# A change to a kernel

A Trainium2 kernel in raw Bass. Each change is traced through the code before it is run; then its result is given, and at the end why.

## The inputs

From the reference program:

~~~python
D_MODEL = 2048
BATCH = 1
SEQ = 256
DEPTH = 1
CHUNK = 64
Q_BLOCK = 128
ROPE_THETA = 10000.0
EPS = 1e-6
MIX_WIDTH = D_MODEL
HEAD_DIM = 128
A_WIDTH = MIX_WIDTH // 2
B_WIDTH = MIX_WIDTH - A_WIDTH
A_HEADS = A_WIDTH // HEAD_DIM
B_HEADS = B_WIDTH // HEAD_DIM
IDX_HEADS = 16
IDX_DIM = 64
TOPK_MAX = 256
SPLITS = (A_WIDTH, A_WIDTH, A_WIDTH, A_WIDTH, IDX_HEADS * IDX_DIM, IDX_DIM, IDX_HEADS,
          B_WIDTH, B_WIDTH, B_WIDTH, B_WIDTH)
N_IN = sum(SPLITS)
GRID_W = 64
N_Q_HEADS = 8
N_KV_HEADS = 2
Q_PER_KV = N_Q_HEADS // N_KV_HEADS
ATTN_W = N_Q_HEADS * HEAD_DIM
KV_W = N_KV_HEADS * HEAD_DIM
HYENA_W = D_MODEL - ATTN_W
HYENA_GROUPS = 8
HYENA_ORDER = 2
SHORT_TAPS = 3
FILTER_EMB = 33
FILTER_HIDDEN = 64
DECAY_TARGET = 1e-2
FAST_DECAY_PCT = 0.3
SLOW_DECAY_PCT = 1.5
IN_W = (HYENA_ORDER + 1) * HYENA_W + ATTN_W + 2 * KV_W + 2 * D_MODEL
D_FF = -(-8 * D_MODEL // (3 * 256)) * 256
_drawn_inputs = setup_inputs
def setup_inputs(seed=0):
    out = dict(first_inputs(seed))
    for name, value in second_inputs(seed + 1).items():
        if name != "x":
            out[name + "_2"] = value
    return out
def setup_inputs(seed=0):
    import zlib
    import numpy as np
    out = dict(_drawn_inputs(seed))
    spreads = {}
    factors = {'ada_b': 3.035,
     'norm_g': 7.099,
     'q_norm_g': 8.0,
     'k_norm_g': 8.0,
     'idx_k_norm_g': 8.0,
     'hgrn_lb_logits': 8.0,
     'hgrn_norm_g': 26.101,
     'b_gate_2': 64.0,
     'hy_conv_b_2': 51.432,
     'flt_b1_2': 64.0,
     'flt_b2_2': 64.0,
     'flt_b3_2': 64.0,
     'flt_freq_2': 64.0,
     'q_norm_g_2': 46.018,
     'k_norm_g_2': 37.933,
     'mix_norm_g_2': 3.631,
     'flt_w1_2': 8.0,
     'flt_w2_2': 8.0,
     'flt_w3_2': 8.0,
     'flt_w4_2': 8.0,
     'ffn_norm_g_2': 8.0}
    for name, (base, spread) in spreads.items():
        noise = np.random.default_rng([zlib.crc32(name.encode()), seed]).standard_normal(out[name].shape)
        drawn = base * np.exp(spread * noise) if base else spread * noise
        out[name] = jnp.asarray(drawn.astype(out[name].dtype))
    for name, factor in factors.items():
        out[name] = (out[name] * factor).astype(out[name].dtype)
    return out
~~~

## The kernel

This version passes the check below. Parts that the changes do not touch are left out, as marked.

~~~python
import math
from contextlib import ExitStack
import numpy as np
import concourse.bass as bass
from concourse import mybir
from concourse.alu_op_type import AluOpType as ALU
F32 = mybir.dt.float32
F32R = mybir.dt.float32r
I32 = mybir.dt.int32
ACT = mybir.ActivationFunctionType
AX = mybir.AxisListType
P = 128
SEQ = 256
TT = SEQ // P
D = 2048
KT = D // P
# ... lines 17 to 19 left out
A_W = 1024
NH = A_W // HD
IDX_H, IDX_D = 16, 64
TOPK = min(256, SEQ // 4)
A_Q, A_K, A_V, A_G, I_Q = (i * A_W for i in range(5))
I_K = 5 * A_W
I_W = I_K + IDX_D
R_Q = I_W + IDX_H
R_F, R_I, R_G = R_Q + A_W, R_Q + 2 * A_W, R_Q + 3 * A_W
N_IN = R_G + A_W
# ... lines 30 to 34 left out
N_IN2 = B_G + 2 * D
# ... lines 36 to 39 left out
GW = 512
CK = 4
RING = 4
HT = 2
PARTS = CK // HT
HRING = 4
# ... lines 46 to 49 left out
N_ADA = 3 * D // GW
# ... lines 51 to 60 left out
GROUPS_IN = ([(R_F + GW * q, GW) for q in range(2)] + [(R_Q + GW * q, GW) for q in range(2)]
             + [(R_I + GW * q, GW) for q in range(2)] + [(I_Q + GW + IQ_W, IQ_W), (I_Q + GW, IQ_W), (I_Q, GW)]
# ... lines 63 to 65 left out
F_AT = 19
# ... lines 67 to 79 left out
GROUPS_I2 = ([(HY * p + GW * q, GW) for p in (2, 1, 0) for q in range(2)] + [(B_Q + GW * q, GW) for q in range(3)]
             + [(B_G + GW * q, GW) for q in range(2 * D // GW)])
# ... lines 82 to 132 left out
            pass
        self.over = True
def build(nc, a, out):
    Gemm.chunks = Gemm.groups_before = 0
    ctx = ExitStack()
    with ctx:
        def sem(name):
            return ctx.enter_context(nc.semaphore(name))
        def sb(name, shape, dt=F32, stack=ctx):
            return stack.enter_context(nc.sbuf_tensor(name, shape, dt))
        st = ExitStack()
        qaT = sb("qaT", [P, NH, SEQ], F32, st)
        kaT = sb("kaT", [P, NH, SEQ], F32, st)
        st.close()
        st = ExitStack()
        qT1 = sb("qT1", [P, NH, SEQ], F32, st)
        kT1 = sb("kT1", [P, NH, SEQ], F32, st)
        st.close()
        x_res = sb("x_res", [P, TT, D])
        ident = sb("ident", [P, P])
        ones = sb("ones", [P, P])
        cols = sb("cols", [P, 2 * P])
        mod_cols = sb("mod_cols", [P, 2 * KT])
        g_col = sb("g_col", [P, KT])
# ... lines 157 to 163 stand in the diff
        nm = sb("nm", [P, 16])
        rs = sb("rs", [P, 16])
        iw = sb("iw", [P, TT, IDX_H])
        hn = sb("hn", [P, 8])
        ho = sb("ho", [P, TT, NH])
        rr = sb("rr", [P, 2, TT])
        inv_f = sb("inv_f", [P, 96])
        pos_i = sb("pos_i", [P, TT], I32)
        pos_f = sb("pos_f", [P, TT])
        w23 = sb("w23", [P, 2, P])
        h3T = sb("h3T", [P, P])
        w1T = sb("w1T", [P, 3, 36])
        f_cols = sb("f_cols", [P, 4])
        xtmp = sb("xtmp", [P, 4, SEQ])
        st = ExitStack()
        w_hi = sb("w_hi", [P, HRING, HT, GW], F32R, st)
        sn_rope = sb("sn_rope", [P, 5, 2 * TT * 96], F32, st)
        st.close()
        st = ExitStack()
        sb("recurrence_below", [P, HRING * HT * GW], F32, st)
        qbT = sb("qbT", [P, NH, SEQ], F32, st)
# ... lines 185 to 190 stand in the diff
        qiT = sb("qiT", [P, IDX_H // 2, SEQ], F32, st)
        kiT = sb("kiT", [P, SEQ], F32, st)
        rp1 = sb("rp1", [P, TT, P], F32, st)
        sc_i = sb("sc_i", [P, TT, SEQ], F32, st)
        turns = sb("turns", [P, 2, 2, TT, HD], F32, st)
        st.close()
        st = ExitStack()
        sb("weights_below", [P, HRING * HT * GW], F32, st)
        sc_pT1 = sb("sc_pT1", [P, 4, TT, P], F32, st)
        st.close()
        st = ExitStack()
        sb("attention_below", [P, HRING * HT * GW], F32, st)
        sc_s = sb("sc_s", [P, 4, SEQ], F32, st)
        sc_p = sb("sc_p", [P, 4, SEQ], F32, st)
        sc_pT = sb("sc_pT", [P, 4, TT, P], F32, st)
        st.close()
        st = ExitStack()
        sb("taps_below", [P, HRING * HT * GW], F32, st)
        hf = sb("hf", [P, TT, HY], F32, st)
        hb = sb("hb", [P, TT, HY], F32, st)
        st.close()
        ring_end = ctx.enter_context(nc.sbuf_tensor("ring_room", [P, 2 * HRING * HT * GW], F32))
        st = ExitStack()
        h_hi = sb("h_hi", [P, KT, SEQ], F32R, st)
        h_lo = sb("h_lo", [P, KT, SEQ], F32R, st)
        st.close()
        st = ExitStack()
        mod_rows = sb("mod_rows", [P, 2, GW], F32, st)
        st.close()
        h_room = ctx.enter_context(nc.sbuf_tensor("h_room", [P, 2 * KT * SEQ], F32))
        st = ExitStack()
        raw = sb("raw", [P, RING, CK, GW], F32, st)
        st.close()
        raw_lo = sb("raw_lo", [P, RING, CK, GW], F32R)
        st = ExitStack()
        sb("hbuf_below", [P, TT, D], F32, st)
        rows_a = sb("rows_a", [P, P], F32, st)
        rows_b = sb("rows_b", [P, P], F32, st)
        w1_rows = sb("w1_rows", [EMB, P], F32, st)
        st.close()
        st = ExitStack()
        proj = sb("proj", [P, TT, N_IN], F32, st)
        trig = sb("trig", [P, 2, TT, 96], F32, st)
        gains = sb("gains", [P, 4, HD], F32, st)
        st.close()
        gate_raw = [proj[:, c, A_Q:A_Q + CK * GW].rearrange("p (k n) -> p k n", k=CK) for c in range(2)]
        lb, lb_tmp = proj[:, :, I_Q:I_Q + A_W], xtmp[:].rearrange("p a n -> p (a n)")
        kc = proj[:, :, R_F:R_F + A_W]
        lf = ka = proj[:, :, A_G:A_G + A_W]
        qa = proj[:, :, R_G:R_G + A_W]
        decays = [proj[:, q // 2, A_V + (q % 2) * GW:A_V + (q % 2) * GW + GW] for q in range(4)]
        sq_junk = proj[:, 1, R_I + 2 * HD:R_I + 3 * HD]
        z_k = [proj[:, 0, R_F:R_F + 9 * P].rearrange("p (q k n) -> p q k n", q=3, k=FK),
               proj[:, 1, R_F:R_F + 9 * P].rearrange("p (q k n) -> p q k n", q=3, k=FK)]
        f_tmp = proj[:, 0, R_F + 9 * P:R_F + 16 * P].rearrange("p (q n) -> p q n", q=7)
        sc_r = proj[:, 0, I_Q:I_Q + A_W].rearrange("p (a n) -> p a n", a=4)
        sc_w = proj[:, 1, I_Q:I_Q + TT * SEQ].rearrange("p (t n) -> p t n", t=TT)
        top8 = proj[:, 1, I_Q + TT * SEQ:I_Q + TT * SEQ + 8 * TT].rearrange("p (t n) -> p t n", t=TT)
        sc_s1 = sc_r
# ... lines 250 to 255 stand in the diff
        st = ExitStack()
        proj2 = sb("proj2", [P, TT, N_IN2], F32, st)
        ax = sb("ax", [P, 2, TT, HD // 2], F32, st)
        gains2 = sb("gains2", [P, 2, HD], F32, st)
        dft = sb("dft", [P, 2, TT, SEQ], F32, st)
        turns2 = sb("turns2", [P, 2, HD], F32, st)
        sq_junk2 = sb("sq_junk2", [P, HD], F32, st)
        st.close()
        st = ExitStack()
        hid_hi = sb("hid_hi", [P, FT_MAIN, SEQ], F32R, st)
        hid_lo = sb("hid_lo", [P, FT_MAIN, SEQ], F32R, st)
        act_t = sb("act_t", [P, 3, TT, GW], F32, st)
        st.close()
        gate_bias_slot = [gate[:, 2 * GW + q * GW:2 * GW + q * GW + GW] for q in range(2)]
        decay = proj2[:, :, B_G:B_G + HY]
        kc_f, ks_f = (proj2[:, :, B_G + (2 + q) * HY:B_G + (3 + q) * HY] for q in range(2))
        z_tok = proj2[:, :, 0:HY]
        x0T = [proj2[:, c // 4, HY + (c % 4) * SEQ:HY + (c % 4) * SEQ + SEQ] for c in range(8)]
        q2T, k2T, v2 = (proj2[:, :, c:] for c in (B_Q, B_K, B_V))
        w4 = gate
        dft_t = gate[:, 0:2 * TT * SEQ].rearrange("p (a t n) -> p a t n", a=2, t=TT)
        merged = proj2[:, :, 0:D]
        y_t = [proj2[:, c // 4, D + (c % 4) * SEQ:D + (c % 4) * SEQ + SEQ] for c in range(8)]
        ps = [ctx.enter_context(nc.psum_tensor(f"ps{i}", [P, TT, GW], F32)) for i in range(2)]
# ... lines 280 to 330 left out
        def high(act, gm, j, n):
# ... lines 332 to 335 left out
            if p >= HRING:
                act.wait_ge(mm_done, p + 1 - HRING)
            e = HT * (p % PARTS)
            nc.scalar.activation(w_hi[:, p % HRING, :, 0:gm.width(j)], raw[:, k % RING, e:e + HT, 0:gm.width(j)],
                                 ACT.Copy).then_inc(hi_done, 1)
        def low(dve, gm, j, n):
            p = gm.part(j, n)
            k = p // PARTS
            e = HT * (p % PARTS)
            dve.wait_ge(hi_done, p + 1)
            nc.vector.tensor_tensor(raw_lo[:, k % RING, e:e + HT, 0:gm.width(j)], raw[:, k % RING, e:e + HT, 0:gm.width(j)], w_hi[:, p % HRING, :, 0:gm.width(j)].bitcast(F32), ALU.subtract)\
              .then_inc(lo_done, 1)
        def multiply_group(pe, gm, j, stat, before=None, beside=None, rows=False):
# ... lines 349 to 352 left out
            for n in range(gm.parts):
# ... lines 354 to 356 left out
                hi = w_hi[:, p % HRING]
                lo = raw_lo[:, (p // PARTS) % RING, HT * (p % PARTS):HT * (p % PARTS) + HT]
                if rows and n == gm.parts - 1:
                    pe.wait_ge(hi_done, p + 1)
                    pe.wait_ge(lo_done, p + 1)
                    for t in range(TT):
                        tok = slice(t * P, t * P + P)
                        for i in range(HT):
                            x_hi, x_lo = stat(HT * n + i, j)
                            for l, w in ((x_hi, hi), (x_lo, hi), (x_hi, lo)):
                                mm = nc.tensor.matmul(ps[pair][:, t], l[:, tok], w[:, i], start=False, stop=(i == HT - 1 and w is lo))
                        mm.then_inc(sig("first_rows") if t == 0 else mm_done, 1)
                    break
                pe.wait_ge(hi_done, p + 1)
                for i in range(HT):
                    k = HT * n + i
# ... lines 373 to 379 left out
                for i in range(HT):
                    k = HT * n + i
                    x_hi, x_lo = stat(k, j)
                    for t in range(TT):
                        mm = nc.tensor.matmul(ps[pair][:, t, 0:gm.width(j)], x_hi[:, t * P:t * P + P], lo[:, i, 0:gm.width(j)],
                                              start=False, stop=(k == kt - 1))
                mm.then_inc(mm_done, 1)
                if beside is not None:
                    beside.step(p)
        def multiply(pe, gm, stat, before=None, beside=None):
            for j in range(gm.groups):
                multiply_group(pe, gm, j, stat, before if j == 0 else None, beside)
        filled = sem("filled")
# ... lines 393 to 396 left out
        def bank(pe, key, reader):
            u = len(order)
            if u >= len(pm):
                r, n = order[u - len(pm)]
                pe.wait_ge(used[r], n)
            count[reader] += 1
            order.append((reader, count[reader]))
            assert key not in units, key
            units[key] = (u, reader, count[reader])
            return pm[u % len(pm)]
        def content(eng, key, reader=None):
# ... lines 408 to 411 left out
            eng.wait_ge(filled, u + 1)
            return pm[u % len(pm)]
        signals = {}
        def sig(name):
            if name not in signals:
                signals[name] = sem(name)
            return signals[name]
# ... lines 419 to 443 left out
        def _(pe):
            def mm(o, l, r, start=True, stop=True, **kw):
                return nc.tensor.matmul(o, l, r, start=start, stop=stop, **kw)
# ... lines 447 to 449 left out
            def turn_unit(name, src, u):
                b = bank(pe, (name, u), "v")
# ... lines 452 to 455 left out
                i.then_inc(filled, 1)
# ... lines 457 to 459 left out
            def turn_vectors():
                pe.wait_ge(sig("rows_in"), 16 * 11)
                pe.wait_ge(sig("rows_clear"), 3)
                for key, t_, n in (("ra", rows_a, P), ("rb", rows_b, P)):
                    nc.tensor.transpose(bank(pe, key, "v")[:, 0:n], t_[:], ident[:]).then_inc(filled, 1)
                nc.tensor.transpose(bank(pe, "w1", "v")[:, 0:EMB], w1_rows[:], ident[0:EMB, 0:EMB]).then_inc(filled, 1)
            pe.wait_ge(sig("c_silu"), 1)
            pe.wait_ge(sig("sums_clear"), 1)
            for i in range(2 * KT):
                k, half = i // 2, i % 2
                pe.wait_ge(landed[i % RING], 16 * (i // RING + 1))
                for q in range(CK):
                    m = mm(mod_sums[CHUNK // 2 * q:CHUNK // 2 * q + 1, half, :], c_sig[:, k:k + 1], raw[:, i % RING, q],
# ... lines 473 to 475 left out
                    turn_vectors()
                if i in H1_TURNED:
                    pe.wait_ge(sig("h1_rows"), 1)
                    turn_unit("h1", hbuf, H1_TURNED.index(i))
            for half in range(2):
                pe.wait_ge(sig(f"mod_read{half}"), 1)
                for q in range(CK):
                    m = nc.tensor.transpose(mod_turns[:, half, q * P:q * P + P], mod_rows[:, half, q * P:q * P + P], ident[:])
                m.then_inc(sig("mod_turned"), 1)
            class Chains:
                def __init__(self, *works):
                    self.works = works
                def step(self, part):
                    for w in self.works:
                        w.step(part)
            def turn_heads_unit(name, src, u, reader):
                b = bank(pe, (name, u), reader)
                for h in (2 * u, 2 * u + 1):
                    for t in range(TT):
                        o = ((h % 2) * TT + t) * P
                        i = nc.tensor.transpose(b[:, o:o + P], src[:, t, h * HD:h * HD + HD], ident[:])
                i.then_inc(filled, 1)
            def recurrence():
# ... lines 499 to 504 stand in the diff
                        m = mm(b[:, 4 * h + 2 * t:4 * h + 2 * t + 2], lf[:, t, h * HD:h * HD + HD], ind[:])
                m.then_inc(filled, 1)
                for q, (n, t) in enumerate(((0, 0), (0, 1), (1, 0), (1, 1))):
                    if q == 3:
# ... lines 509 to 515 stand in the diff
                        yield HEAD_AT + 2 * h
                        inside(h)
                    if h >= 1:
                        yield HEAD_AT + 2 * h + 1
                        recur(h - 1)
            def turn_scaled(n):
                for x, (name, src) in enumerate((("qa", qa), ("ka", ka), ("qb", proj[:, :, R_Q:R_Q + A_W]))):
                    for u in (2 * n, 2 * n + 1):
                        yield TURN_AT[n] + x
                        pe.wait_ge(sig("scaled"), 8 * (n + 1))
                        turn_heads_unit(name, src, u, "a")
            def inside(h):
                pe.wait_ge(sig("decays"), 16)
                evacuated(pe, g_in, IN_RI + h // 4)
                for q in range(2):
                    b = bank(pe, ("ds", h, q), "v")
                    part = slice(CHUNK * q, CHUNK * q + CHUNK)
                    for t in range(TT - q):
                        m = mm(b[:, t * HD:t * HD + HD], kc[part, t, h * HD:h * HD + HD],
                               proj[part, t, R_I + h * HD:R_I + h * HD + HD])
                    m.then_inc(filled, 1)
                drained(("qb", h // 2))
                b = bank(pe, ("aT", h), "v")
                for t in range(TT):
                    for r in range(0, P, CHUNK // 2):
                        end = (r // CHUNK + 1) * CHUNK
                        m = mm(b[r:r + CHUNK // 2, t * P + r:t * P + end], kaT[:, h, t * P + r:t * P + r + CHUNK // 2],
                               qaT[:, h, t * P + r:t * P + end], skip_group_check=True)
                m.then_inc(filled, 1)
            def recur(h):
                pe.wait_ge(sig("state_ready"), h + 1)
                pe.wait_ge(sig("a_ready"), h + 1)
                b = bank(pe, ("oT", h), "v")
                for t in range(TT):
                    mm(b[:, t * HD:t * HD + HD], at_buf[:, TT * (h % 2) + t], proj[:, t, R_I + h * HD:R_I + h * HD + HD])
                    for c in (2 * t, 2 * t + 1):
                        if c:
                            r = CHUNK * (c % 2)
                            m = mm(b[r:r + CHUNK, t * HD:t * HD + HD], qbT[:, h, c * CHUNK:c * CHUNK + CHUNK],
                                   state[:, h % 2, c - 1], start=False, skip_group_check=True)
                m.then_inc(filled, 1)
            def index():
                for u in range(IDX_H // 4):
                    yield INDEX_AT[0] + u // 2
                    pe.wait_ge(sig("qi_roped"), 1)
                    turn_heads_unit("qi", proj[:, :, I_Q:I_Q + A_W], u, "a")
                yield INDEX_AT[0] + 2
                pe.wait_ge(sig("ki_roped"), 1)
                b = bank(pe, ("ki", 0), "a")
                for t in range(TT):
                    i = nc.tensor.transpose(b[:, t * P:t * P + P], rp1[:, t], ident[:])
                i.then_inc(filled, 1)
                for t in range(TT):
                    nk = P * (t + 1)
                    for j in range(0, IDX_H // 2, 2):
# ... lines 571 to 573 left out
                        b = [bank(pe, ("ix", t, j + r), "a") for r in range(2)]
                        for q in range(2):
                            for r in range(2):
                                part = slice(IDX_D * r, IDX_D * r + IDX_D)
                                m = mm(b[r][:, q * SEQ:q * SEQ + nk], qiT[part, j + q, t * P:t * P + P], kiT[part, 0:nk])
                                if q:
                                    m.then_inc(filled, 1)
            def gate_rows():
                for j in range(ADA_GATE):
                    yield GATE_SUM_AT + j
                    pe.wait_ge(gate_used, RING * ADA_GATE + 2)
                    mm(bank(pe, ("gate", j), "v")[:, :], ones[:], gate[:, j * GW:j * GW + GW]).then_inc(filled, 1)
            def attend_beside():
                for x, (name, c0) in enumerate((("q", A_Q), ("k", A_K))):
                    for u in range(NH // 2):
                        yield QK_AT + 3 * x + u // 2
                        pe.wait_ge(sig("qk_roped"), x + 1)
                        turn_heads_unit(name, proj[:, :, c0:c0 + A_W], u, "a")
                drained(("k", NH // 2 - 1))
                n = len(AT_STEPS)
                for i in range(n + 6):
                    yield AT_AT + i
                    if i < n:
                        t, h = AT_STEPS[i]
                        mm(bank(pe, ("at1", "s", i), "v")[:, 0:at_keys(i)], qT1[:, h, t * P:t * P + P],
                           kT1[:, h, 0:at_keys(i)]).then_inc(filled, 1)
                    if 0 <= i - 3 < n:
                        pe.wait_ge(sig("at1_weights"), i - 3 + 1)
                        b = bank(pe, ("at1", "w", i - 3), "a")
                        for c in range(at_keys(i - 3) // P):
                            m = nc.tensor.transpose(b[:, c * P:c * P + P], sc_p1[:, (i - 3) % 4, c * P:c * P + P], ident[:])
                        m.then_inc(filled, 1)
                    if 0 <= i - 6 < n:
                        t, h = AT_STEPS[i - 6]
                        drained(("at1", "w", i - 6))
                        b = bank(pe, ("at1", "o", i - 6), "v")
                        for c in range(t + 1):
                            m = mm(b[:, 0:HD], sc_pT1[:, (i - 6) % 4, c], proj[:, c, A_V + h * HD:A_V + h * HD + HD],
                                   start=(c == 0), stop=(c == t))
                        m.then_inc(filled, 1)
            def turn_mix(u):
                pe.wait_ge(sig("mix_a" if u < 4 else "mix_r"), 1 + (u % 4) // 2)
                b = bank(pe, ("mix", u), "v")
# ... lines 617 to 620 left out
                i.then_inc(filled, 1)
# ... lines 622 to 649 left out
            def filter_spectrum():
                for n in range(2):
                    yield i2(LAYER_AT[n])
                    pe.wait_ge(sig(f"sin{n + 1}"), 1)
                    mm(bank(pe, ("layer", n), "v")[:, 0:P], w23[:, n], h3T[:]).then_inc(filled, 1)
                for n in range(4):
# ... lines 656 to 659 left out
                    b = [bank(pe, ("taps", odd, n), "v") for odd in range(2)]
                    for odd, t in ((1, 0), (0, 1), (0, 0), (1, 1)):
                        part = slice(HID * t, HID * t + HID)
                        m = mm(b[odd][P // 2 * t:P // 2 * t + P // 2, :], h3T[part, :].rearrange("p (m s) -> p s m", s=2)[:, odd],
                               w4[part, n * GW:n * GW + GW], skip_group_check=True)
                        if (odd, t) in ((0, 0), (1, 1)):
                            m.then_inc(filled, 1)
                yield i2(NORM_AT)
                pe.wait_ge(sig("abs_ready"), 1)
                b = bank(pe, "norm", "v")
                for c in range(8):
                    m = mm(b[:, c:c + 1], decay[:, 0, c * P:c * P + P], ones[:, 0:1])
                m.then_inc(filled, 1)
                for i in range(8):
# ... lines 674 to 678 left out
                    mm(bank(pe, ("spec", n, j, odd), "v" if odd else "a")[:, :], dft[:, j, odd, 0:P],
                       (hf, hb)[j][:, odd, n * GW:n * GW + GW]).then_inc(filled, 1)
            def hyena():
# ... lines 682 to 686 left out
                for t in range(TT):
                    yield i2(Z_AT + t)
                    pe.wait_ge(sig("z_ready"), 1)
                    for u in range(2):
                        b = bank(pe, ("z", t, u), "a")
                        for c in range(4):
                            m = nc.tensor.transpose(b[:, c * P:c * P + P], y_t[4 * u + c].rearrange("p (m s) -> p s m", s=2)[:, t], ident[:])
                        m.then_inc(filled, 1)
                for i in range(8):
# ... lines 696 to 698 left out
                    mm(bank(pe, ("zspec", n, j, odd), "v" if odd else "a")[:, :], dft[:, j, odd, 0:P],
                       z_tok[:, odd, n * GW:n * GW + GW]).then_inc(filled, 1)
                for c in range(8):
# ... lines 702 to 705 left out
                    b = bank(pe, ("conv", c), "v")
                    for odd in range(2):
                        for j, src in ((0, kc_f), (1, ks_f)):
                            m = mm(b[:, odd * P:odd * P + P], src[:, odd, c * P:c * P + P], dft_t[:, j, 1, odd * P:odd * P + P],
                                   start=(j == 0), stop=(j == 1))
                    m.then_inc(filled, 1)
            def attend_second():
                for u in range(NH // 2 + 1):
# ... lines 714 to 717 left out
                    else:
                        b = bank(pe, ("k2", 0), "a")
# ... lines 720 to 722 left out
                        i.then_inc(filled, 1)
                n = TT * NH
                for i in range(n + 6):
# ... lines 726 to 728 left out
                    if i < n:
                        t, h = i // NH, i % NH
                        g = h // 4
                        mm(bank(pe, ("at2", "s", i), "v")[:, 0:SEQ].rearrange("p (t n) -> p t n", t=TT), q2T[:, t, h * HD:h * HD + HD],
                           k2T[:, :, g * HD:g * HD + HD]).then_inc(filled, 1)
                    if 0 <= i - 3 < n:
                        pe.wait_ge(sig("at2_weights"), i - 3 + 1)
                        b = bank(pe, ("at2", "w", i - 3), "a")
                        for c in range(TT):
                            m = nc.tensor.transpose(b[:, c * P:c * P + P], sc_p[:, (i - 3) % 4, c * P:c * P + P], ident[:])
                        m.then_inc(filled, 1)
                    if 0 <= i - 6 < n:
                        g = (i - 6) % NH // 4
                        drained(("at2", "w", i - 6))
                        b = bank(pe, ("at2", "o", i - 6), "v")
                        for c in range(TT):
                            m = mm(b[:, 0:HD], sc_pT[:, (i - 6) % 4, c], v2[:, c, g * HD:g * HD + HD], start=(c == 0), stop=(c == TT - 1))
                        m.then_inc(filled, 1)
# ... lines 747 to 781 left out
            def turn_rest(n):
                if n in REST_AT:
                    turn_act(main + REST_AT.index(n))
                if n == FT_MAIN // HT:
# ... lines 786 to 790 left out
        def _(dve):
# ... lines 792 to 800 left out
            def turned_by(key):
                dve.wait_ge(filled, units[key][0] + 1)
            def sine(sn, dst, arg, w, cos_w, last):
# ... lines 804 to 808 left out
                link(v.tensor_scalar(n_, n_, ROUND, None, ALU.subtract))
# ... lines 810 to 829 left out
                link(v.tensor_scalar(m_, m_, ROUND, None, ALU.subtract))
# ... lines 831 to 836 left out
            def low_of_first(u):
# ... lines 838 to 842 left out
                for k in (2 * u, 2 * u + 1):
                    i = v.tensor_tensor(h_lo[:, k], xtmp[:, k % 4], h_hi[:, k].bitcast(F32), ALU.subtract)
                i.then_inc(used["v"], 1)
            def tile_lows(name, at, k0=0, scale=None):
                base = tiles[0]
                tiles[0] += len(at)
                for u, p in enumerate(at):
# ... lines 850 to 853 left out
                    if scale is None or scale(2 * u) is None:
                        i = v.tensor_tensor(h_lo[:, k:k + 2], b[:, :].rearrange("p (k n) -> p k n", k=2),
                                            h_hi[:, k:k + 2].bitcast(F32), ALU.subtract)
                    else:
                        for q in range(2):
                            i = v.scalar_tensor_tensor(h_lo[:, k + q], b[:, q * SEQ:q * SEQ + SEQ], scale(2 * u + q),
                                                       h_hi[:, k + q].bitcast(F32), ALU.mult, ALU.subtract)
                    i.then_inc(used["v"], 1)
            def row_scale(name, q, at):
# ... lines 863 to 866 left out
                v.tensor_scalar(r, r, 1.0 / D, EPS, ALU.mult, ALU.add).then_inc(sig(name + "_ms"), 1)
# ... lines 868 to 873 left out
            def groups(gm, js, done=None, spares=()):
                for j in js:
                    for n in range(gm.parts):
                        low(dve, gm, j, n)
                        if n == HRING - 2 and done is not None and (j or gm in behind):
# ... lines 879 to 881 left out
            def normalise(name):
                dve.wait_ge(sig(name + "_sq"), 4 * TT)
                link(v.tensor_reduce(hs[:, 0, 0:TT], hs[:, 1, 0:4 * TT].rearrange("p (t a) -> p t a", a=4), AX.X, ALU.add))
                v.tensor_scalar(hs[:, 0, 0:TT], hs[:, 0, 0:TT], 1.0 / D, EPS, ALU.mult, ALU.add).then_inc(sig(name + "_ms"), 1)
# ... lines 886 to 899 left out
            def rotate(x, c, s):
# ... lines 901 to 909 left out
                v.tensor_tensor(x4[:, :, 0], t1[:, :, 0], t2[:, :, 1], ALU.subtract).then_inc(v_chain, 1)
# ... lines 911 to 949 left out
            link(v.tensor_tensor(wl_, wh_, w_, ALU.subtract))
            link(v.tensor_tensor(wh_, wh_, wl_, ALU.subtract))
            link(v.tensor_tensor(wl_, w_, wh_, ALU.subtract))
            dve.sem_inc(sig("w1_split"), 1)
            def before_products():
# ... lines 955 to 967 left out
                for q in range(2):
                    v.tensor_tensor(lb[:, q], lb[:, q], lb_tmp, ALU.subtract).then_inc(sig("lb_less"), 1)
# ... lines 970 to 1003 left out
                low(dve, g_in, 0, u)
                low_of_first(u)
            def gate_row():
                dve.wait_ge(sig("gate_row"), 16)
                for i in range(ADA_GATE * RING):
                    g, c = i // RING, i % RING
                    yield GATE_AT[i]
                    dve.wait_ge(gate_landed[i % 2], 16 * (i // 2 + 1))
                    acc = gate[:, g * GW:g * GW + GW]
                    for k in range(CK):
                        x = v.scalar_tensor_tensor(acc, gate_raw[i % 2][:, k], c_sig[:, CK * c + k:CK * c + k + 1], acc,
                                                   ALU.mult, ALU.add)
                        if k < CK - 1:
                            x.then_inc(sig("gate_step"), 1)
                            dve.wait_ge(sig("gate_step"), 3 * i + k + 1)
                        else:
                            x.then_inc(gate_used, 1)
                            dve.wait_ge(gate_used, 2 + i + 1)
                        yield 0.7
            def recurrence():
                for t in range(TT):
                    yield F_AT + 2 * t
                    dve.wait_ge(sig("rf_sig"), 1)
                    f = proj[:, t, R_F:R_F + A_W]
# ... lines 1028 to 1033 stand in the diff
                    link(v.tensor_scalar(kc[:, t], kc[:, t], -1.0, 1.0, ALU.mult, ALU.add))
                link(v.memset(at_buf[:], 0.0))
                for m, (n, t) in enumerate(((0, 0), (0, 1), (1, 0), (1, 1))):
                    yield D_AT[m] + 2 * LEAD
                    dve.wait_ge(sig("decays"), 4 * (m + 1))
                    evacuated(dve, g_in, IN_RQ + n)
                    c = slice(n * GW, n * GW + GW)
                    qc = proj[:, t, R_Q + n * GW:R_Q + n * GW + GW]
                    for q, (o, x) in enumerate(((qa[:, t, c], qc), (ka[:, t, c], kc[:, t, c]), (qc, qc), (kc[:, t, c], kc[:, t, c]))):
                        v.tensor_tensor(o, x, decays[q], ALU.mult).then_inc(sig("scaled"), 1)
                        dve.wait_ge(sig("scaled"), 4 * m + q + 1)
                        yield 0.7
                drained("dec")
                for h in range(NH + 1):
                    if h < NH:
                        yield HEAD_AT + 2 * h + LEAD
                        b = content(dve, ("ds", h, 0), "v")
                        b1 = content(dve, ("ds", h, 1))
                        if h >= 2:
                            turned_by(("oT", h - 2))
                        st_ = state[:, h % 2]
                        link(v.tensor_copy(st_[:, 0], b[:, 0:HD]))
                        link(v.scalar_tensor_tensor(st_[:, 1], st_[:, 0], dec[:, h, 1:2], b1[:, 0:HD], ALU.mult, ALU.add))
                        i = v.scalar_tensor_tensor(st_[:, 2], st_[:, 1], dec[:, h, 2:3], b[:, HD:2 * HD], ALU.mult, ALU.add)
# ... lines 1058 to 1167 left out
            def rotate_gained(x, w, t):
# ... lines 1169 to 1177 left out
                v.tensor_tensor(x4[:, :, 0], t1[:, :, 0], t2[:, :, 1], ALU.subtract).then_inc(v_chain, 1)
                links[0] += 1
                link(v.tensor_tensor(x4[:, :, 1], t1[:, :, 1], t2[:, :, 0], ALU.add))
            def queries_and_keys():
# ... lines 1182 to 1198 left out
                for t in range(TT):
                    for h in range(0, IDX_H, 8):
                        rotate(heads(proj, I_Q, IDX_H, IDX_D)[:, t, h:h + 8], cos_i[:, t], sin_i[:, t])
# ... lines 1202 to 1266 left out
            def filter_taps():
# ... lines 1268 to 1296 left out
                for t in range(TT):
                    link(v.tensor_tensor(w4v[:, t], hf[:, t], hb[:, t], ALU.subtract))
# ... lines 1299 to 1312 left out
            def slots(key, x, n, j):
# ... lines 1314 to 1316 left out
                if j:
                    link(v.tensor_tensor(x[:, 1, o], b[:, :], x[:, 0, o], ALU.subtract))
                else:
                    link(v.tensor_tensor(x[:, 1, o], x[:, 0, o], b[:, :], ALU.subtract))
                v.tensor_tensor(x[:, 0, o], x[:, 0, o], b[:, :], ALU.add).then_inc(used["v"], 1)
                drained(key + (1,))
            def hyena():
# ... lines 1324 to 1348 left out
                def slot_product(n, q):
# ... lines 1350 to 1356 left out
                    link(v.tensor_tensor(zc, zc, zs, ALU.subtract))
                    link(v.tensor_tensor(zs, flat_tmp[:, 0:GW], flat_tmp[:, GW:2 * GW], ALU.add))
                def parities(n, j):
                    o = slice(n * GW, n * GW + GW)
                    x, dst = ((hf, kc_f), (hb, ks_f))[j]
                    for q in range(2):
                        v.tensor_tensor(dst[:, q, o], x[:, 0, o], x[:, 1, o], ALU.subtract if q != j else ALU.add).then_inc(v_chain, 1)
# ... lines 1364 to 1384 left out
                for u in range(4):
                    yield i2(Y_AT + u)
                    dve.wait_ge(sig("y_hi"), u + 1)
                    y = proj2[:, u // 2, D + (u % 2) * 2 * SEQ:D + (u % 2) * 2 * SEQ + 2 * SEQ].rearrange("p (k n) -> p k n", k=2)
                    v.tensor_tensor(h_lo[:, 2 * u:2 * u + 2], y, h_hi[:, 2 * u:2 * u + 2].bitcast(F32), ALU.subtract)\
                     .then_inc(sig("y_lo"), 1)
            def rotate_second(x, w, t):
# ... lines 1392 to 1405 left out
                v.tensor_tensor(ax_[:, :, 0], a1[:, :, 0], a2[:, :, 1], ALU.subtract).then_inc(v_chain, 1)
# ... lines 1407 to 1492 left out
            def branches(j):
# ... lines 1494 to 1497 left out
                mg, gt = merged[:, :, o], proj2[:, :, B_G + D * (j % 2):B_G + D * (j % 2) + D][:, :, o]
# ... lines 1499 to 1518 left out
            def act_lows(g):
                for u in range(2):
                    dve.wait_ge(sig("act_hi"), g * 2 + (u + 1))
                    v.tensor_tensor(hidden(h_lo, hid_lo, g, u), act_bank(g, u)[:, :], hidden(h_hi, hid_hi, g, u).bitcast(F32),
                                    ALU.subtract).then_inc(sig("act_used"), 1)
# ... lines 1524 to 1538 left out
            for g in range(n_ff):
                if g:
                    groups(g_f, (2 * g,), lambda j: activate(j // 2))
                for n in range(g_f.parts):
                    low(dve, g_f, 2 * g + 1, n)
                    if n == HRING - 1 and 1 <= g <= main:
# ... lines 1545 to 1547 left out
            for j in range(g_d.groups):
                for n in range(g_d.parts):
                    low(dve, g_d, j, n)
                    if j == 0 and n - HRING + 1 in REST_AT:
                        act_lows(main + REST_AT.index(n - HRING + 1))
                    if j and n == HRING - 2:
# ... lines 1554 to 1563 left out
        def _(act):
# ... lines 1565 to 1570 left out
            def turned_by(key):
                act.wait_ge(filled, units[key][0] + 1)
# ... lines 1573 to 1581 left out
            def tile_highs(name, at, k0=0, scale=None):
                for u, p in enumerate(at):
# ... lines 1584 to 1586 left out
                    if scale is None or scale(2 * u) is None:
                        i = s.activation(h_hi[:, k:k + 2], b[:, :].rearrange("p (k n) -> p k n", k=2), ACT.Copy)
                    else:
                        for q in range(2):
                            i = s.activation(h_hi[:, k + q], b[:, q * SEQ:q * SEQ + SEQ], ACT.Copy, scale=scale(2 * u + q))
# ... lines 1592 to 1601 left out
            def groups(gm, js, done=None, behind=None, spares=()):
                for j in js:
                    for n in range(gm.parts):
                        high(act, gm, j, n)
                        if n == HRING - 2 and done is not None and gm.g0 + j:
                            done(j - 1)
                        if n == HRING and behind is not None:
# ... lines 1609 to 1634 left out
            act.dma_start(tri[:], a["tri"]).then_inc(sig("masks_in"), 16)
            act.dma_start(causal[:], a["causal"]).then_inc(sig("masks_in"), 16)
            act.dma_start(ind[:], a["ind"]).then_inc(sig("masks_in"), 16)
# ... lines 1638 to 1643 left out
            act.wait_ge(sig("gate_clear"), 1)
            act.dma_start(gate[0:1, :], a["ada_b"][:, 2 * D:3 * D]).then_inc(sig("gate_row"), 16)
            act.wait_ge(sig("w23_clear"), 1)
            for q, name in enumerate(("flt_w2_2", "flt_w3_2")):
                for hf_ in range(2):
                    r = slice(hf_ * HID, hf_ * HID + HID)
                    act.dma_start(w23[r, q, r], a[name][0]).then_inc(sig("w23_in"), 16)
            turned_by("w1")
            act.dma_start(lb, a["hgrn_lb_logits"].unsqueeze(0).to_broadcast([P, 2, A_W])).then_inc(sig("lb_in"), 16)
            act.wait_ge(sig("x_in"), 16)
            for j in range(D // GW):
                squares("h1", j)
            root("h1")
            act.wait_ge(sig("lb_less"), 2)
            s.activation(lb, lb, ACT.Exp).then_inc(sig("lb_exp"), 1)
            act.wait_ge(ada_used, 2 * KT - 1)
            s.activation(mod_rows[:, 0], mod_sums[:, 0], ACT.Copy).then_inc(sig("mod_read0"), 1)
            for n in range(2):
                high(act, g_in, 0, n)
            act.wait_ge(sig("mod_ready"), 1)
            for u in range(KT // 2):
                tile_of_first(u)
                if u + 2 < g_in.parts:
                    high(act, g_in, 0, u + 2)
# ... lines 1668 to 1673 stand in the diff
                    s.activation(m, m, ACT.Sqrt).then_inc(sig(name + "_root"), 1)
            def read_in(j):
                pair = multiplied(act, g_in, j)
                o, w = GROUPS_IN[j]
                if j == IN_Q:
                    act.wait_ge(gate_used, RING * ADA_GATE + 2)
                f = ACT.Sigmoid if j < IN_RQ else ACT.Silu if j < IN_RI or j >= IN_AG else ACT.Copy
                i = s.activation(proj[:, :, o:o + w], pair[:, :, 0:w], f)
                i.then_inc(evac[pair_of(g_in, j)], 1)
                if j == IN_RQ - 1:
                    for q in range(2):
                        evacuated(act, g_in, IN_F + q)
                    act.sem_inc(sig("rf_sig"), 1)
            def recurrence():
                for t in range(TT):
# ... lines 1689 to 1694 stand in the diff
                for m, (n, t) in enumerate(((0, 0), (0, 1), (1, 0), (1, 1))):
                    if m == 3:
                        yield from heads_turned(0)
                    yield D_AT[m] + LEAD
                    if m:
                        act.wait_ge(sig("scaled"), 4 * m)
                    b = content(act, ("D", t, n, 0), "a")
                    s.activation(decays[0], b[:, :], ACT.Exp).then_inc(sig("decays"), 1)
                    s.activation(decays[1], b[:, :], ACT.Exp, scale=-1.0).then_inc(used["a"], 1)
                    for j in (1, 2):
                        yield D_AT[m] + j + LEAD
                        b = content(act, ("D", t, n, j), "a")
                        s.activation(decays[j + 1], b[:, :], ACT.Exp).then_inc(used["a"], 1)
                    act.wait_ge(used["a"], units[("D", t, n, 2)][2])
                    act.sem_inc(sig("decays"), 3)
                yield from heads_turned(1)
                yield OUT_AT
                act.wait_ge(sig("or_ready"), 1)
                act.dma_start(sc_i[:], a["adm"]).then_inc(sig("adm_in"), 16)
                for t in range(TT):
                    yield OUT_AT + t
                    s.activation(qa[:, t], proj[:, t, R_Q:R_Q + A_W], ACT.Square).then_inc(sig("or_sq"), 1)
                yield OUT_AT + LEAD + 2
                act.wait_ge(sig("or_ms"), 1)
                s.activation(ho[:], ho[:], ACT.Sqrt).then_inc(sig("or_root"), 1)
            def head_unit(name, dst, u):
                b = content(act, (name, u), "a")
                s.activation(dst[:, 2 * u:2 * u + 2].rearrange("p h n -> p (h n)"), b[:, :], ACT.Copy).then_inc(used["a"], 1)
# ... lines 1723 to 1727 left out
            def index():
# ... lines 1729 to 1733 left out
                s.activation(kiT[:], b[:, 0:SEQ], ACT.Copy).then_inc(used["a"], 1)
# ... lines 1735 to 1748 left out
            def attend_beside():
# ... lines 1750 to 1754 left out
                for i in range(n + 2):
# ... lines 1756 to 1762 left out
                    if i >= 2:
# ... lines 1764 to 1767 left out
                        s.activation(sc_pT1[:, x % 4].rearrange("p c n -> p (c n)")[:, 0:at_keys(x)], b[:, 0:at_keys(x)],
                                     ACT.Copy).then_inc(used["a"], 1)
            def norms():
                yield g_in.part(IN_S + 2, 1)
                roots("ki", (hn[:, 0:TT],))
                for x, (c0, j0) in enumerate(((A_Q, IN_Q), (A_K, IN_K))):
                    for q in range(2):
                        yield g_in.part(j0 + q + 1, HRING - 1)
# ... lines 1776 to 1789 left out
                for h in range(NH):
                    for t in range(TT):
                        k = heads(proj, A_K)[:, t, h]
                        i = s.activation(k, k, ACT.Copy, scale=hs[:, t, NH + h:NH + h + 1])
# ... lines 1794 to 1807 left out
            def gate_loads():
                ada_v = a["ada_w"][0].rearrange("(p k) n -> p k n", k=KT)
                for i in range(ADA_GATE * RING):
# ... lines 1811 to 1813 left out
                    act.dma_start(gate_raw[i % 2], ada_v[:, CK * c:CK * c + CK, 2 * D + g * GW:2 * D + g * GW + GW])\
# ... lines 1815 to 1828 left out
            def out_i2(j):
# ... lines 1830 to 1832 left out
                for t in range(TT):
                    i = s.activation(proj2[:, t, PLACE_I2[j]:PLACE_I2[j] + GW], pair[:, t], ACT.Copy, scale=rr[:, 0, t:t + 1])
# ... lines 1835 to 1848 left out
            def filter_spectrum():
                yield i2(HRING + 8)
# ... lines 1851 to 1857 left out
                for i in range(4):
# ... lines 1859 to 1862 left out
                    s.activation((kc_f, ks_f)[j][:, 0, o], b[:, :], ACT.Copy).then_inc(used["a"], 1)
# ... lines 1864 to 1866 left out
            def hyena():
                for t in range(TT):
                    yield i2(Z_AT + t + LEAD)
                    for u in range(2):
                        b = content(act, ("z", t, u), "a")
                        turned_by(("x0", 3))
                        s.activation(z_tok[:, t, u * GW:u * GW + GW], b[:, :], ACT.Copy).then_inc(used["a"], 1)
                for i in range(4):
# ... lines 1875 to 1877 left out
                    s.activation((hf, hb)[j][:, 0, n * GW:n * GW + GW], b[:, :], ACT.Copy).then_inc(used["a"], 1)
                yield i2(CONV_AT - 2)
                act.wait_ge(sig("dft_t_in"), 16)
                for j in range(2):
                    s.activation(dft_t[:, j, 1].rearrange("p (s m) -> p s m", s=2), dft_t[:, j, 0].rearrange("p (m s) -> p s m", s=2), ACT.Copy)\
                     .then_inc(sig("dft_t_parted"), 1)
                for u in range(4):
                    yield i2(Y_AT + u)
                    act.wait_ge(sig("y_ready"), 1)
                    y = proj2[:, u // 2, D + (u % 2) * 2 * SEQ:D + (u % 2) * 2 * SEQ + 2 * SEQ].rearrange("p (k n) -> p k n", k=2)
                    s.activation(h_hi[:, 2 * u:2 * u + 2], y, ACT.Copy).then_inc(sig("y_hi"), 1)
            def squares_second():
                for x, (c0, n, j0, j1) in enumerate(((B_Q, NH, I2_Q, I2_Q + 1), (B_K, 2, I2_KV, I2_KV))):
                    for h in range(n):
                        if h % 4 == 0:
                            yield g_i2.part(j0 + h // 4 + 1, HRING - 1)
# ... lines 1894 to 1904 left out
            def attend_second():
                for u in range(NH // 2 + 1):
# ... lines 1907 to 1909 left out
                    for t in range(TT):
                        i = s.activation(dst[:, t].rearrange("p (h n) -> p h n", h=2),
                                         b[:, :].rearrange("p (h t n) -> p t h n", h=2, t=TT)[:, t], ACT.Copy)
# ... lines 1913 to 1917 left out
                for i in range(n + 2):
# ... lines 1919 to 1925 left out
                    if i >= 2:
# ... lines 1927 to 1930 left out
                        s.activation(sc_pT[:, x % 4].rearrange("p c n -> p (c n)"), b[:, 0:SEQ], ACT.Copy).then_inc(used["a"], 1)
# ... lines 1932 to 1947 left out
            def act_highs(g):
                for u in range(2):
                    act.wait_ge(sig("act_turned"), g * 2 + (u + 1))
                    s.activation(hidden(h_hi, hid_hi, g, u), act_bank(g, u)[:, :], ACT.Copy).then_inc(sig("act_hi"), 1)
            main = FT_MAIN // 4
            for g in range(n_ff):
                groups(g_f, (2 * g,), None, None if g else lambda j: squares_h3(g_o2.groups), () if g else ((chain, 1e9),))
                for n in range(g_f.parts):
                    high(act, g_f, 2 * g + 1, n)
                    if n == HRING - 1:
# ... lines 1958 to 1968 left out
            for j in range(g_d.groups):
                for n in range(g_d.parts):
                    high(act, g_d, j, n)
                    if j == 0 and n - HRING + 1 in REST_AT:
                        act_highs(main + REST_AT.index(n - HRING + 1))
        @block.sync
        def _(sp):
            ada_v = a["ada_w"][0].rearrange("(p k) n -> p k n", k=KT)
            for i in range(2 * KT):
# ... lines 1978 to 1980 left out
                sp.dma_start(raw[:, i % RING].rearrange("p k n -> p (k n)"), ada_v[:, k, D * half:D * half + D]).then_inc(landed[i % RING], 16)
            def beside_in(j):
                if j == g_in.groups - 1:
                    sp.wait_ge(filled, units[("at1", "s", len(AT_STEPS) - 1)][0] + 1)
# ... lines 1985 to 2011 left out
        def _(pool):
# ... lines 2013 to 2017 left out
            def filter_sum(e):
# ... lines 2019 to 2021 left out
                for j in range(FK):
# ... lines 2023 to 2025 left out
                    for stage in (((p_, z_, w_, ALU.mult), (e_, zh, wh, ALU.mult)),
                                  ((e_, e_, p_, ALU.subtract), (s_, acc, p_, ALU.add), (q_, zl, wh, ALU.mult)),
                                  ((e_, e_, q_, ALU.add), (b_, s_, acc, ALU.subtract)),
                                  ((q_, zh, wl, ALU.mult), (d_, s_, b_, ALU.subtract), (t_, p_, b_, ALU.subtract)),
                                  ((e_, e_, q_, ALU.add), (d_, acc, d_, ALU.subtract)),
# ... lines 2031 to 2072 left out
def constants():
# ... lines 2074 to 2101 left out
    tri = np.stack([upto.astype(f) - mid.astype(f), upto.astype(f), (same & (row > col)).astype(f)], 1)
    limit = (tok // CHUNK + 1) * CHUNK
    adm = np.where(tok[None, :] < limit[:, None], 0.0, MASKED).astype(f)
    return {
# ... lines 2106 to 2112 left out
        "tri": tri.astype(f),
# ... lines 2114 to 2117 left out
def kernel(**inputs):
# ... lines 2119 to 2126 left out
    out = nc.dram_tensor("out_x", (1, SEQ, D), F32, kind="ExternalOutput").ap()
    build(nc, aps, out)
    return run_bass_kernel_spmd(nc, [arrays], core_ids=[0]).results[0]["out_x"]
~~~

## The check

Each version is built for the chip and then run in the instruction-level simulator with its race detector on. The run must end, and the outputs must be finite and agree with the reference within bounds. A version can fail by a data race, a semaphore race, a deadlock, NaN or inf, wrong values, a read of memory that it has not written, or a refusal by the build. The simulator fills memory that was never written with NaN and refuses most reads of bytes that still belong to an earlier tile. The race detector takes semaphore waits and drains, with what follows from them, as order. Queue order serves between TensorE's matmuls and transposes, except in the row-tile case below; on another engine it does not order a compute instruction's write after an earlier compute instruction's read, whatever the distance. It also counts as data races, when nothing orders them, two engines on one PSUM bank and 32-partition quadrant, reads included; two matmuls from different row tiles of one tiling mode into one bank and quadrant; and two Pool instructions in which different Q7 cores both read or both write the same 16 partitions, the cores being counted from each operand's start partition. A wait on an engine's compute instruction covers its earlier compute instructions. Most reads of SBUF or PSUM bytes last written under another tensor's name are refused, padding included.

## Change 1, to the kernel above

~~~diff
--- before.py
+++ after.py
@@ -157,7 +157,10 @@
         c_col = sb("c_col", [P, KT])
         c_sig = sb("c_sig", [P, KT])
         gate = sb("gate", [P, D])
-        tri = sb("tri", [P, 3, P])
+        st = ExitStack()
+        tri = sb("tri", [P, 3, P], F32, st)
+        st.close()
+        tri_r = sb("tri_r", [P, 3, P], F32R)
         causal = sb("causal", [P, P], I32)
         ind = sb("ind", [P, 2])
         hs = sb("hs", [P, 2, 16])
@@ -185,6 +188,10 @@
         at_buf = sb("at_buf", [P, 4, P], F32, st)
         state = sb("state", [P, 2, 3, P], F32, st)
         dec = sb("dec", [P, NH, 4], F32, st)
+        st.close()
+        st = ExitStack()
+        sb("logs_below", [P, HRING * HT * GW], F32, st)
+        lf_lo = sb("lf_lo", [P, TT, TT, GW], F32R, st)
         st.close()
         st = ExitStack()
         sb("index_below", [P, HRING * HT * GW], F32, st)
@@ -250,6 +257,10 @@
         sc_p1 = proj[:, 1, I_Q:I_Q + A_W].rearrange("p (a n) -> p a n", a=4)
         sel_add = sc_i
         sn_filter = xtmp[:].rearrange("p a n -> p (a n)")[:, 0:5 * P].rearrange("p (a n) -> p a n", a=5)
+        st = ExitStack()
+        proj_r = sb("proj_r", [P, TT, N_IN], F32R, st)
+        st.close()
+        lf_hi = proj_r[:, :, I_Q:I_Q + A_W]
         st = ExitStack()
         hbuf = sb("hbuf", [P, TT, D], F32, st)
         st.close()
@@ -499,6 +510,7 @@
                 yield D_AT[0] - 1
                 pe.wait_ge(sig("lf_ready"), TT)
                 pe.wait_ge(sig("masks_in"), 48)
+                pe.wait_ge(sig("tri_rounded"), 1)
                 b = bank(pe, "dec", "a")
                 for h in range(NH):
                     for t in range(TT):
@@ -509,7 +521,10 @@
                         yield from turn_scaled(0)
                     for j in range(3):
                         yield D_AT[q] + j
-                        mm(bank(pe, ("D", t, n, j), "a")[:, :], tri[:, j], lf[:, t, n * GW:n * GW + GW]).then_inc(filled, 1)
+                        pe.wait_ge(sig("lf_lows"), t + 1)
+                        b = bank(pe, ("D", t, n, j), "a")
+                        mm(b[:, :], tri_r[:, j], lf_hi[:, t, n * GW:n * GW + GW], stop=False)
+                        mm(b[:, :], tri_r[:, j], lf_lo[:, n, t], start=False).then_inc(filled, 1)
                 yield from turn_scaled(1)
                 for h in range(NH + 1):
                     if h < NH:
@@ -1028,6 +1043,11 @@
                     link(v.tensor_tensor(f, f, lb[:, 1], ALU.mult))
                     yield F_AT + 2 * t + 1
                     v.tensor_tensor(f, f, lb[:, 0], ALU.add).then_inc(sig("f_ready"), 1)
+                for t in range(TT):
+                    yield F_AT + 5 + t
+                    dve.wait_ge(sig("lf_highs"), t + 1)
+                    v.tensor_tensor(lf_lo[:, :, t], lf[:, t].rearrange("p (n c) -> p n c", n=TT),
+                                    lf_hi[:, t].bitcast(F32).rearrange("p (n c) -> p n c", n=TT), ALU.subtract).then_inc(sig("lf_lows"), 1)
                 yield D_AT[0] + LEAD
                 dve.wait_ge(sig("lf_ready"), TT)
                 for t in range(TT):
@@ -1668,6 +1688,8 @@
             for q, name in enumerate(("q_norm_g", "k_norm_g", "idx_k_norm_g", "hgrn_norm_g")):
                 w = IDX_D if q == 2 else HD
                 act.dma_start(gains[:, q, 0:w], a[name][0].partition_broadcast(P)).then_inc(sig("gains_in"), 16)
+            act.wait_ge(sig("masks_in"), 48)
+            s.activation(tri_r[:], tri[:], ACT.Copy).then_inc(sig("tri_rounded"), 1)
             def roots(name, columns):
                 act.wait_ge(sig(name + "_ms"), 1)
                 for i, m in enumerate(columns):
@@ -1689,6 +1711,9 @@
                     yield F_AT + 4 + t
                     act.wait_ge(sig("f_ready"), t + 1)
                     s.activation(lf[:, t], kc[:, t], ACT.Ln).then_inc(sig("lf_ready"), 1)
+                    act.wait_ge(sig("lf_ready"), t + 1)
+                    act.wait_ge(sig("f_ready"), TT)
+                    s.activation(lf_hi[:, t], lf[:, t], ACT.Copy).then_inc(sig("lf_highs"), 1)
                 yield D_AT[0] - 1 + LEAD
                 b = content(act, "dec", "a")
                 s.activation(dec[:].rearrange("p h c -> p (h c)"), b[:, 0:4 * NH], ACT.Exp).then_inc(used["a"], 1)
~~~

### Trace

1. Hunks in order.
 - `tri` becomes a closed stack tensor, and `tri_r` [P,3,P] F32R is allocated after it.
 - `lf_lo` [P,TT,TT,GW] F32R sits above a `logs_below` filler.
 - `proj_r` F32R is laid at the stack point of `proj`; `lf_hi` is its columns `I_Q:I_Q + A_W`.
 - PE waits for `tri_rounded`.
 - Each D matmul becomes two F32R matmuls (hi, then lo) behind `lf_lows`.
 - DVE forms `lf_lo` at `F_AT + 5 + t` and increments `lf_lows`.
 - ACT rounds `tri` into `tri_r`.
 - ACT copies `lf` into `lf_hi` after `lf_ready` t+1 and `f_ready` TT, and increments `lf_highs`.

2. `tri`/`tri_r` placement. `tri` takes 3*128*4 = 1536 bytes. The stack closes, so `tri_r` starts at the same byte with the same size, and `causal` and `ind` keep their addresses. The DMA writes `tri` and adds 16 to `masks_in`. The other two DMAs bring it to 48, and ACT waits for 48, the full count, as the Trainium skill's DMA page requires before landed data is relied on. The activation reads `tri` under its own name and writes `tri_r` element over element, 4 bytes onto 4 bytes. PE reads only `tri_r[:, j]`, after `tri_rounded` 1. No printed line reads `tri` after that. The values are differences of 0/1 masks, so they are -1, 0 or 1 and survive rounding.

3. `proj_r` address. Between `proj` and `proj_r` the printed lines allocate nothing permanent: the `proj` stack closes, and the rest are views. `raw_lo` is the last permanent tensor before both, so `proj_r` coincides with `proj`. It has the same shape and adds no space.

4. Who else uses columns I_Q (4096 to 5119)? `lb` does, with both rows. DVE for each t multiplies by `lb[:, 1]` and adds `lb[:, 0]`, then increments `f_ready`. Could ACT overwrite `lb[:, 0]` with `lf_hi[:, 0]` while t=1 still needs it? For t=0 ACT waits `f_ready` 1, issues Ln, waits `lf_ready` 1, then `f_ready` 2. The second increment comes from the t=1 add, and its wait covers the earlier multiply. That is enough for both rows.

5. Does this extra wait stall? DVE issues the t=1 add at `F_AT + 3` = 22. ACT reaches the wait at `F_AT + 4` = 23, by which time `high` of part 22 is already issued. DVE needs `hi_done` 23 for `low` of part 22, and `rf_sig`, which ACT raised in `read_in(1)` at part 18. Neither needs anything ACT issues after the wait.

6. Later use of I_Q. `read_in` writes proj I_Q for groups 6, 7 and 8. With 8 parts a group, `multiplied` for group 6 means `mm_done` about 56. F_AT is 19, in group 2. D_AT is in omitted lines. The D results must precede `inside(h)`, which consumes R_I (groups 4 and 5). If D_AT lies before part 55, the matmul that signals 56 is behind every D matmul in the PE queue, and the ACT wait covers the `lf_hi` reads. D(t,n,·) also feeds ACT's `decays`, which ACT drains itself. The three pieces 296, 296 and 512 (taking IQ_W as 296) rewrite the whole 1024 columns under `proj`, so later proj reads of I_Q find their own name. `gate_raw` (A_Q, A_K), `decays` (A_V) and `ka` (A_G) do not touch these columns.

7. `lf_lo` address. `logs_below` is 4*2*512*4 = 16384 bytes. `lf_lo` is 2*2*512*4 = 8192, covering 16384 to 24576 of this region. `qbT` is 8*256*4 = 8192 at the same offset, and `at_buf` starts at 24576. So `at_buf[:]` memset, `state` and `dec` are untouched, and the overlap is exactly `qbT`.

8. When does `qbT` overwrite it? `lf_lo[:, n, t]` is at n*4096 + t*2048. Head pair u of `qbT` is 2048 bytes at u*2048.
 - PE runs D q=0 (n0,t0), q=1 (n0,t1), q=2 (n1,t0), then `turn_scaled(0)`, then q=3 (n1,t1).
 - `turn_scaled(0)` covers u=0,1, bytes 0 to 4095: the n=0 half, already consumed. ACT writes there after `content` of ("qb", u), i.e. a `filled` value that PE posts after D q=0,1. The page on TensorE says matmuls complete in program order, so the reads are over.
 - q=3 reads bytes 6144 to 8191. `turn_scaled(1)` covers u=2,3, bytes 4096 to 8191, and comes after q=3.
 The index order `[:, n, t]` is what makes this fit; a t-major layout would have lost n1's neighbour. Writer and reader agree: DVE writes `lf_lo[:, :, t]` as [P,2,512], PE reads `lf_lo[:, n, t]`.

9. Earlier occupants of those bytes: `sn_rope` (5*384*4 = 7680 bytes at the same offset). If a rope sine ran after DVE's write at part 24, it would clash. Its call site is left out. The printed names point to scratch for the phase before products, but no printed line closes this. `qiT`, `sc_pT1`, `sc_s` and `hf` are index, attention and filter work; index and attention also need groups evacuated later.

10. DVE subtraction. It waits `lf_highs` t+1; that ACT completion covers Ln too, so `lf` and `lf_hi` are both present. Both inputs are in SBUF starting at partition 0, output is F32R like the `low` instruction, and 1024 splits as 2*512.

11. `ka` aliases `lf`. DVE writes `ka[:, t, c]` in step m. Is that ordered after DVE's own read of `lf[:, t]` and ACT's copy read? The write waits `decays` 4(m+1). ACT produced them from D banks, PE filled those after `lf_lows` t+1, and this follows `lf_highs` t+1. For m=0, t=0 and for m=1, t=1 the chain is complete. PE's `dec` reads of `lf` precede D on the queue.

12. PE pair. The first matmul has start, no stop; the second has start=False with the default stop, and increments `filled`. Both target one `bank` of 512 fp32 with K=128, one row tile, nothing between them. One increment per unit remains, so the `filled` numbering holds. Both operands of each are F32R with rounded writers, as in `multiply_group`. High plus low keeps nearly all fp32 bits, and the tri factors are exact, so the log sums are near the former fp32 result.

13. Deadlock around PE's `lf_lows`. PE at D_AT[0] waits for DVE work at part 24, which waits for ACT at 23; at q=1 it waits for part 25, which waits for ACT at 24. `high` of part p needs `mm_done` p-3, so ACT can run about four parts past a stalled PE. D_AT[0] of 22 or more suffices. The `dec` step one part before already needs ACT's part 24 work, so D_AT[0] is at least about 21. The DVE product on R_Q is read after group 2 is evacuated at part 26, which suggests a D_AT[0] well above 22. The value itself is not printed.

14. Forecast. No fault is established. The riskiest access is the write of `lf_hi` over `lb`, closed by `act.wait_ge(sig("f_ready"), TT)`; next is `lf_lo` under `qbT`, closed by the placement of `turn_scaled(0)` after q=2 and of `turn_scaled(1)` after q=3. What remains is the unseen timing of `sn_rope` and the unseen D_AT. A pass is expected.

Verdict before the run: it passes the check (chance of passing: 82 in 100).

### Result

The version passed the check. It also gave the right result on a Trainium2 chip.

## Why change 1 passed

A near version failed with a data race:

~~~text
RaceCondition: Single-core race (core 0)
WRITE(proj_r) without proper synchronization with prior op READ(proj) which is DVE instruction #123, but this WRITE is only synchronized with DVE instructions through #115.
Prior Instruction I-11093 : DVE TensorTensor out=[dt.float32@proj_set+15520:[[18592, 128], [1, 1024]]] in=[dt.float32@proj_set+15520:[[18592, 128], [1, 1024]], dt.float32@proj_set+4096:[[18592, 128], [1, 1024]]] op=AluOpType.add  update:S[f_ready]++1
[cut]
~~~

From that version to this one:

~~~diff
--- before.py
+++ after.py
@@ -1713,4 +1713,5 @@
                     s.activation(lf[:, t], kc[:, t], ACT.Ln).then_inc(sig("lf_ready"), 1)
                     act.wait_ge(sig("lf_ready"), t + 1)
+                    act.wait_ge(sig("f_ready"), TT)
                     s.activation(lf_hi[:, t], lf[:, t], ACT.Copy).then_inc(sig("lf_highs"), 1)
                 yield D_AT[0] - 1 + LEAD
~~~

`lf_hi` is columns `I_Q:I_Q + A_W` of `proj_r`, which lies on `proj`; `lb` is the same columns of `proj`. ACT's copy for t=0 writes row 0 of them, offsets 4096 to 5119. DVE still reads `lb[:, 0]` for t=1: `v.tensor_tensor(f, f, lb[:, 0], ALU.add).then_inc(sig("f_ready"), 1)`. `act.wait_ge(sig("f_ready"), TT)` holds ACT until that second increment. The t=1 copy overwrites `lb[:, 1]`, whose last use is the t=1 multiply before that add.

The near version lacks only this wait. It has `f_ready` t+1 and `lf_ready` t+1, so for t=0 it knows of one add. Its message names the pair: a `WRITE(proj_r)` against DVE instruction #123, an add that updates `f_ready`, with order known only through #115. The offsets fit. A row of `proj` is 9296 elements, so 9296 + 6224 (`R_F`) = 15520 is `f` at t=1, and the second input at 4096 is `lb[:, 0]`. That #115 is the t=0 add is likely; its operands are not printed.

The deciding rule comes from the check: accesses by two engines to the same bytes, at least one of them a write, need a semaphore path, here a write after a read. The aliasing comes from the code.

The passing version also ran correctly on a chip. The near version on a chip: not run.

The trace in hindsight. The forecast was right. Step 4 decided it: it found the t=1 read of `lb[:, 0]` and closed it with the wait that the near version lacks. Step 8 is false in "The index order `[:, n, t]` is what makes this fit; a t-major layout would have lost n1's neighbour". With t outermost, bytes 0 to 4095 would hold (n0,t0) and (n1,t0), read at q=0 and q=2, both before `turn_scaled(0)`; (n1,t1) would still be at 6144. Placing `turn_scaled(0)` after q=2 and `turn_scaled(1)` after q=3 suffices for either order. Steps 6, 9 and 13 rested on left-out lines: the values of `D_AT`, none of which is printed, that of `IQ_W`, and where the sine scratch `sn_rope` is used. The pass settles these doubts for this version in the simulator: no race, foreign read or deadlock was reported.

To carry over. When a new tensor name is laid over columns of an older one, list each later-trip read of the old view on other engines, and check that the writer is ordered after the last trip that reads the bytes it overwrites, not merely after its own trip.
